# A change to a kernel

A Trainium2 kernel in raw Bass. Each change is traced through the code before it is run; then its result is given, and at the end why.

## The inputs

From the reference program:

~~~python
D_MODEL = 1024
BATCH = 1
SEQ = 256
DEPTH = 2
HEAD_DIM = 64
POOL_WIDTH = D_MODEL // 4
POOL_WINDOWS = (2, 4, 8, 16)
N_POOL_GROUPS = len(POOL_WINDOWS)
POOL_GROUP_DIM = POOL_WIDTH // N_POOL_GROUPS
CONV_WIDTH = (3 * D_MODEL) // 8
CONV_KERNEL = 31
SGU_WIDTH = D_MODEL - POOL_WIDTH - CONV_WIDTH
SGU_HEADS = SGU_WIDTH // HEAD_DIM
CHUNK = 128
D_MIX = POOL_WIDTH + CONV_WIDTH + SGU_WIDTH
D_IN = POOL_WIDTH + 2 * CONV_WIDTH + 2 * SGU_WIDTH
D_FF = ((8 * D_MODEL // 3 + 127) // 128) * 128
N_EXPERTS = 8
TOP_K = 2
D_FF_EXPERT = 7 * D_MODEL // 2
N_MOD = 6
EPS = 1e-6
CTX_LEN = 256
GRID_W = 64
HG_WIDTH = D_MODEL // 2
HG_DIM = 128
HG_HEADS = HG_WIDTH // HG_DIM
CHUNK_2 = 64
DA_WIDTH = D_MODEL // 4
DA_HEADS = 4
DA_V = DA_WIDTH // DA_HEADS
DA_QK = DA_V // 2
DA_QK_WIDTH = DA_HEADS * 2 * DA_QK
Q_BLOCK = 128
ROPE_THETA = 10000.0
ROPE_AXIS_DIM = DA_QK // 2
FT_WIDTH = D_MODEL // 4
FT_GROUPS = 4
MIX_WIDTH = HG_WIDTH + DA_WIDTH + FT_WIDTH
def setup_inputs(seed=0):
    out = dict(first_inputs(seed))
    for name, value in second_inputs(seed + 1).items():
        if name != "x":
            out[name + "_2"] = value
    return out
def setup_inputs(seed=0):
    import zlib
    import numpy as np
    out = dict(_drawn_inputs(seed))
    spreads = {}
    factors = {'conv_b': 5.903,
     'conv_ln_b': 4.011,
     'router_b': 4.011,
     'norm_g_2': 3.037,
     'hg_lb_logits_2': 8.0,
     'hg_onorm_2': 8.0,
     'da_subln_2': 8.0}
    for name, (base, spread) in spreads.items():
        noise = np.random.default_rng([zlib.crc32(name.encode()), seed]).standard_normal(out[name].shape)
        drawn = base * np.exp(spread * noise) if base else spread * noise
        out[name] = __import__('jax').numpy.asarray(drawn.astype(out[name].dtype))
    for name, factor in factors.items():
        out[name] = (out[name] * factor).astype(out[name].dtype)
    return out
~~~

## The kernel

This version passes the check below. Parts that the changes do not touch are left out, as marked.

~~~python
import math
from contextlib import ExitStack
import numpy as np
import concourse.bass as bass
from concourse import mybir
ALU = mybir.AluOpType
ACT = mybir.ActivationFunctionType
F32 = mybir.dt.float32
U8 = mybir.dt.uint8
I32 = mybir.dt.int32
AX_X = mybir.AxisListType.X
P = 128
D = 1024
KC = D // P
SEQ = 256
TX = SEQ // P
# ... lines 17 to 23 left out
FF = 2816
FFC = FF // P
GU = 256
E_ = 8
# ... lines 28 to 31 left out
HEADS = 4
# ... lines 33 to 36 left out
ATT_SCALE = 32 ** -0.5
# ... lines 38 to 41 left out
    def up(self, sem, by=1):
        s = id(sem)
        if self.it is None:
            self.n[s] = self.n.get(s, 0) + by
            return self.n[s]
        assert s in self.per, sem
        self.k[s] = self.k.get(s, 0) + by
        return self.it * self.per[s] + (self.n.get(s, 0) + self.k[s])
    def at(self, sem):
        s = id(sem)
        now = self.n.get(s, 0) + self.k.get(s, 0)
        return now if self.it is None else self.it * self.per[s] + now
# ... lines 54 to 62 left out
GU_MODS = {0: [[], [(1, 0), (1, 1)], [(1, 2)], [(1, 3), (2, 4)], [(1, 4)], [(1, 5), (2, 5)], [(1, 6)], [(1, 7), (2, 6)],
               [(1, 8)], [(1, 9), (2, 7)], [(1, 10), (1, 11)]],
           2: [[(3, 0)], [], [(3, 1)], [], [(3, 2)], [], [(3, 3)], [(3, 4)], [(3, 5)], [], [(3, 6)]]}
DOWN_MODS = {0: [[(2, n)] for n in range(4)], 2: [[(3, n)] for n in range(7, 12)]}
SUM_STEPS = {2: {6: (3, 0), 11: (3, 1), 15: (3, 2)}}
PAIRS = 20
# ... lines 69 to 95 left out
def shape_constants():
# ... lines 97 to 110 left out
    for g, w in enumerate(POOL_WINDOWS):
        for t in range(SEQ):
            lo, hi = max(t - w // 2, 0), min(t + w // 2, SEQ)
# ... lines 114 to 140 left out
def program(nc, a, out, stages):
    ctx = ExitStack()
    with ctx:
# ... lines 144 to 152 left out
        gate_bc = sb("gate_bc", [P, 2, D])
# ... lines 154 to 165 left out
        rows = sb("mod_rows", [P, 512])
# ... lines 167 to 170 left out
        st = sb("stats", [P, 64])
        eps = sb("eps", [P, 1])
        free_marks = sb("free_marks", [1, 16])
        arena = sb("arena", [P, 16384])
        def view(off, *shape):
            n = int(np.prod(shape))
            names = "abcd"[:len(shape)]
            v = arena[:, off:off + n]
            if len(shape) > 1:
                v = v.rearrange(f"p ({' '.join(names)}) -> p {' '.join(names)}",
                                **{c: s for c, s in zip(names[1:], shape[1:])})
            return v
# ... lines 183 to 206 left out
        ybuf = view(12288, 4, D)
        def mod_sums(L, i, g=0):
# ... lines 209 to 216 left out
        hT_flat = hT[:, :, :].rearrange("p k t -> p (k t)")
        mix_flat = mixT[:, :, :].rearrange("p k t -> p (k t)")
        def part(flat, off, *shape):
            n = int(np.prod(shape))
            names = "abcd"[:len(shape)]
            v = flat[:, off:off + n]
            if len(shape) > 1:
                v = v.rearrange(f"p ({' '.join(names)}) -> p {' '.join(names)}",
                                **{c: s for c, s in zip(names[1:], shape[1:])})
            return v
# ... lines 227 to 236 left out
        pick_wT = part(mix_flat, 3008, 2, TX, P)
        router = sb("router", [P, KC, E_])
        router_bias = sb("router_bias", [P, E_])
        rt = part(mix_flat, 3600, 31, TX, E_)
# ... lines 241 to 249 left out
        xn_flat = xn[:, :, :].rearrange("p s n -> p (s n)")
        gate_flat = gate_bc[:, :, :].rearrange("p s n -> p (s n)")
        q_dec = view(12288, 2, 2, HG)
        state = part(mix_flat, 1024, 2, HEADS, P)
        dqk = part(mix_flat, 0, 4, 512)
        bounds = cols[:, 118:134].rearrange("p (d l h) -> p d l h", d=2, l=2)
        bound_cols = sb("bound_cols", [P, 3, 2, HEADS])
        bound_tmp, one_less_bound, lower_bound = (bound_cols[:, i, :, :] for i in range(3))
        dqkT = part(xn_flat, 0, 4, 512)
        o_square = part(xn_flat, 1024, 2, HG)
# ... lines 260 to 265 stand in the diff
            return part(xn_flat, 512 * (i + 1), 4, P)
        near_scores = part(xn_flat, 1024, 2, 2, P)
        dft_tok = part(gate_flat, 0, TX, 512)
        dft_ch = part(gate_flat, 1024, 2, P)
        fu = part(gate_flat, 1280, 512)
        k_dec = part(gate_flat, 0, 2, 2, HG)
        probs = view(14336, 2, 512)
        weights = view(15360, 2, 512)
        wT = part(mix_flat, 0, 2, 4, P)
        od_tok = part(mix_flat, 1024, 4, 256)
        od_square = part(gate_flat, 1792, 256)
# ... lines 277 to 280 left out
        psum = ctx.enter_context(nc.psum_tensor("banks", [P, 8, 512], F32))
# ... lines 282 to 297 left out
        gate_ready = sem("gate_ready")
# ... lines 299 to 305 left out
        dve_link = sem("dve_link")
# ... lines 307 to 328 left out
        hb_done = sem("hb_done")
        down_done = sem("down_done")
        y_gated = sem("y_gated")
        y_squared = sem("y_squared")
# ... lines 333 to 355 left out
        root_ready = sem("root_ready")
# ... lines 357 to 367 left out
        pair_copied = sem("pair_copied")
        pair_added = sem("pair_added")
        weight_sums_made = sem("weight_sums_made")
        tok_sums_made = sem("tok_sums_made")
        landed2 = [sem(f"second_landed{j}") for j in range(SLOTS)]
        freed2 = [sem(f"second_freed{j}") for j in range(SLOTS)]
        def landed_of(L):
            return landed if L < 2 else landed2
        def freed_of(L):
            return freed if L < 2 else freed2
        def slot_of(g, i):
            return {17: 3, 18: 0}.get(i, i % SLOTS) if g == 0 else i % SLOTS
        def cond_of(L, s):
            return 0 if L < 2 else 1 + s
        def mods_of_ffn(L):
            gu, down = GU_MODS.get(L, []), DOWN_MODS.get(L, [])
# ... lines 384 to 389 stand in the diff
            if L in SUM_STEPS:
                return [SUM_STEPS[L][i]] if i in SUM_STEPS[L] else []
            return [(M, n // 4) for M, n in (mods_of_step(L, i - 1) if i else ()) if on_vector(M, n) and n % 4 == 3]
        def sum_bank(L, i):
            return 6 if L == 2 else 2 if i < 11 else 0
        def mods_of_mixer(L):
            return MIXER_MODS.get(L, (None, ()))
# ... lines 397 to 451 left out
        MX, NMX, DEN, RDEN, LAM, HS = (24, 52), (26, 54), (28, 56), (30, 58), 32, 36
# ... lines 453 to 493 left out
        T_OUT = [2, 2, 4, 2]
        slot_k1024 = [w.rearrange("p k n -> p (k n)").rearrange("p (k n) -> p k n", n=D)
# ... lines 496 to 500 left out
        def _(sp):
            c = Count()
            L = 0
            def const_in(dst, src, sem):
                sp.dma_start(dst, src).then_inc(sem, 16)
# ... lines 506 to 508 left out
            def claim(j, it=0, step=0):
                frd = freed_of(L)[j]
                sp.wait_ge(frd, it + (c.at(frd) + step + 1))
            turn = [0, 0]
            uses = {}
            def next_slot():
                g = int(L >= 2)
                turn[g] += 1
                j = slot_of(g, turn[g] - 1)
                uses[g, j] = uses.get((g, j), 0) + 1
                return j
            def plain(src):
                j, k = next_slot(), src.shape[1]
                h = (k + 1) // 2
                claim(j)
                for lo, hi in ((0, h), (h, k)):
                    sp.dma_start(ring[j][:, lo:hi, 0:src.shape[2]], src[:, lo:hi, :]).then_inc(landed_of(L)[j], 16)
                c.up(freed_of(L)[j])
            def mods(loads):
                for M, n in loads:
                    j, (g, r) = next_slot(), divmod(n, 4)
                    mod_at[M, n] = j, uses[int(L >= 2), j]
                    claim(j)
                    for kk in range(2):
                        sp.dma_start(slot_k2048[j][:, kk, :], ada[M][:, 2 * r + kk, g * 2048:(g + 1) * 2048])\
                            .then_inc(landed_of(L)[j], 16)
                    c.up(freed_of(L)[j])
            def ffn(gate, up, down):
                with_gu, with_down = mods_of_ffn(L)
                for b in range(11):
                    j = next_slot()
                    gu_at[L, b] = j, uses[int(L >= 2), j]
                    claim(j)
                    sp.dma_start(ring[j][:, :, 0:GU], gate[:, :, b * GU:(b + 1) * GU]).then_inc(landed_of(L)[j], 16)
# ... lines 543 to 548 stand in the diff
            def moe(batch):
                def expert(e):
                    for s in range(21):
                        j, rank = s % 7, s // 7
                        claim(j, e * 3, rank)
                        if s == SLOTS:
                            sp.wait_ge(x_ready, start_x(1) + TX)
                        if s < 12:
                            u, quarter = divmod(s, 4)
                            for h, w in enumerate((moe_gate, moe_up)):
                                sp.dma_start(slot_wide[j][:, :, h, :],
                                             w[bass.ds(e, 1), :, 2 * quarter:2 * quarter + 2, u * D:(u + 1) * D])\
                                    .then_inc(landed_of(L)[j], 16)
                        elif s < 14:
                            half = s - 12
                            for h, w in enumerate((moe_gate, moe_up)):
                                sp.dma_start(slot_gu[j][:, :, h, :],
                                             w[bass.ds(e, 1), :, 4 * half:4 * half + 4, 3 * D:FFE])\
                                    .then_inc(landed_of(L)[j], 16)
                        else:
                            lo = 4 * (s - 14)
                            for h in range(2):
                                sp.dma_start(slot_k1024[j][:, 2 * h:2 * h + 2, :],
                                             moe_down[bass.ds(e, 1), :, lo + 2 * h:lo + 2 * h + 2, :])\
                                    .then_inc(landed_of(L)[j], 16)
# ... lines 574 to 576 left out
                else:
                    for e in range(E_):
                        expert(e)
                        if e == 3:
                            sp.wait_ge(routed, 1)
# ... lines 582 to 602 left out
            def late_consts():
# ... lines 604 to 612 left out
                sp.wait_ge(pool_cleared, 1)
# ... lines 614 to 628 left out
            for L in stages:
                if L < 2:
                    M, groups = mods_of_mixer(L)
                    with_in = [(M, 4 * g + r) for g in groups for r in range(4)]
                    for s, (lo, w) in enumerate(C1_COLS):
                        if L == s == 0:
                            sp.wait_ge(landed[3], 32)
# ... lines 636 to 646 left out
                else:
                    l = L - 2
                    for j, lo in enumerate(C2_COLS[:SLOTS]):
                        if L == 2:
                            sp.wait_ge(freed[j], c.at(freed[j]) - 3 * E_ * (BATCHES - 1) + 1)
                        plain(w_in2[l][:, :, lo:lo + 512])
                    sp.wait_ge(x_ready, start_x(L))
                    for dst, src in ((dft_tok, a["k_dft_tok"].rearrange("(t p) n -> p t n", p=P)),
# ... lines 655 to 658 left out
                        sp.dma_start(dst, src).then_inc(params2_in, 16)
# ... lines 660 to 665 left out
                if L == 1:
                    over = moe(0)
                    with sp.If(over > 0):
                        for batch in range(1, BATCHES):
                            moe(batch)
                        for j in range(7):
                            sp.wait_ge(freed[j], c.at(freed[j]) + 1)
                if L >= 2:
                    ffn(ffn2_in[L - 2][:, :, 0:FF], ffn2_in[L - 2][:, :, FF:2 * FF], ffn2_down[L - 2])
            for t in range(TX):
                sp.wait_ge(x_ready, start_x(4) - TX + 1 + t)
                sp.dma_start(out[0, t * P:(t + 1) * P, :], x[:, t, :]).then_inc(stored, 16)
            sp.wait_ge(stored, 16 * TX)
        def banks(lo, n=1):
# ... lines 680 to 683 left out
        def _(pe):
            c = Count()
            owed = []
            def tag(ins):
                if owed:
                    ins.then_inc(owed.pop(0), 1)
                return ins
            def pay(bank):
                while owed:
                    tag(pe.matmul(psum[0:1, bank, 510:512], ones[:, 0:1], ones[:, 0:2], start=True, stop=True))
# ... lines 694 to 701 left out
            def take(L):
                j, at = reserve(L)
                pe.wait_ge(landed_of(L)[j], at)
                return j
            def skip(L):
                reserve(L)
            def mods_sum(L, M, g, bank):
                j, use = mod_at[M, 4 * g + 3]
                pe.wait_ge(freed_of(L)[j], use + 1)
# ... lines 711 to 842 left out
            def out_proj1(L, w_out):
                w = [j for j, _ in w_out]
                M, groups = mods_of_mixer(L)
                def rows(t, n, ks):
# ... lines 847 to 923 left out
            def mixer2(L):
# ... lines 925 to 1043 left out
                def gate_part(n, lv):
# ... lines 1045 to 1047 left out
                    elif lv in of:
                        first = 2 * (len(of) * n + of.index(lv))
# ... lines 1050 to 1156 left out
            def ffn(L, T):
                ffT, _ = ff_space(T)
                with_gu, with_down = mods_of_ffn(L)
                waiting = []
                def ride(loads):
                    for M, n in loads:
# ... lines 1163 to 1166 left out
                        if n % 4 == 3:
                            waiting.append((M, n // 4))
                def sum_up(i):
                    for M, g in groups_after(L, i):
                        if L == 0 and i >= 11:
                            pe.wait_ge(hb_done, last_hidden)
                        mods_sum(L, M, g, sum_bank(L, i))
                        waiting.append((M, g))
# ... lines 1175 to 1198 left out
                def turn_cover():
                    pe.wait_ge(hb_done, hidden + 4)
# ... lines 1201 to 1206 left out
                def pair_products(p, j, cc):
                    gate, up = ([ring[j][:, k, h * GU + cc * P:h * GU + (cc + 1) * P] for k in range(KC)] for h in range(2))
                    lo, hi = slice(0, 2 * P), slice(2 * P, 4 * P)
# ... lines 1210 to 1220 left out
                    product(near, lo, gate[0:4], tokens(0, lo), True).then_inc(gu_done, 1)
                    pe.wait_ge(weight_sums_made, 4 * (p + 1))
                    if p == 0:
                        pe.wait_ge(tok_sums_made, 4)
                    tag(product(far, lo, mixed(0), summed(1), True))
                    product(far, hi, up[0:4], summed(3)).then_inc(gu_done, 1)
                    if p == 0:
                        turn_cover()
                    pe.wait_ge(pair_copied, 2 * p + 1)
                    tag(product(near, hi, mixed(1), summed(2)))
                    product(near, lo, gate[4:8], tokens(4, lo)).then_inc(gu_done, 1)
                    pe.wait_ge(pair_added, 2 * p + 1)
                    tag(product(far, lo, mixed(2), tokens(4, hi)))
                    product(far, hi, up[4:8], summed(4)).then_inc(gu_done, 1)
                for b in range(len(js), 11):
                    j = take(L)
                    for cc in range(2):
                        u = 2 * b + cc
                        n = u - first_u
                        if n < 2:
                            pe.wait_ge(hb_done, hidden + (2 * n + 2 if T == 4 else n + 1))
                        else:
                            pe.wait_ge(hb_done, hidden + 4 + n - 1)
                        if T == 4:
# ... lines 1245 to 1247 left out
                            continue
                        for half, dst in enumerate(ff_banks(u, T)):
# ... lines 1250 to 1260 left out
                    owed.append(freed_of(L)[j])
# ... lines 1262 to 1264 left out
                    if s < max(T // 2, 1):
                        if s == 0:
                            pe.wait_ge(cover_copied, c.up(cover_copied))
                        else:
                            pe.wait_ge(gate_ready, c.up(gate_ready))
                        spread(4, diag1 if L == 0 else diag_ffn[:, s, :, :])
                pe.wait_ge(gate_ready, c.up(gate_ready))
# ... lines 1272 to 1277 stand in the diff
                    if n == 0 and kb == 2:
                        pe.wait_ge(hb_done, last_hidden)
                    for t in range(T):
                        if n == 0 and kb == 0 and t == 2:
                            pe.wait_ge(hb_done, last_hidden - 1)
                        if T == 4 and n == 1 and kb == 0 and t >= 2:
                            pe.wait_ge(y_gated, gated + t - 1)
                        bank = down_bank(T, n, t)
                        for k in range(kn):
                            mm = pe.matmul(psum[:, bank, :], ffT[:, 8 * kb + k, t * P:(t + 1) * P], ring[j][:, k, :],
# ... lines 1288 to 1294 left out
                        if kb == 2:
                            mm.then_inc(down_done, 1)
# ... lines 1297 to 1300 left out
                    owed.append(freed_of(L)[j])
                    sum_up(11 + s)
                    ride(with_down[s])
                if L == 0:
                    warm(4, 0)
                    turn_tile(0, 2)
                    warm(2, 0)
                    turn_tile(1, 4)
# ... lines 1309 to 1316 stand in the diff
                                   start=(k == 0), stop=(k == KC - 1))
                    if k < KC - 1:
                        tag(mm)
                mm.then_inc(logits, 1)
            def route_positions():
                pe.wait_ge(selected, c.up(selected))
                sel = [rt[:, SEL, t, :] for t in range(TX)]
# ... lines 1324 to 1340 left out
            def scatter(done=scattered):
# ... lines 1342 to 1346 left out
                for t in range(TX):
                    for ab in range(2):
                        for n in range(2):
                            rows = slice(64 * n, 64 * n + 64)
# ... lines 1351 to 1353 left out
            def moe(batch):
# ... lines 1355 to 1359 left out
                def expert(half, first=False, last=False):
                    here = set()
                    def arrived(n):
                        if n not in here:
                            here.add(n)
                            pe.wait_ge(landed[n % 7], c.up(landed[n % 7], 32))
# ... lines 1366 to 1387 left out
                    def down(s):
# ... lines 1389 to 1459 left out
            for L in stages:
# ... lines 1461 to 1464 left out
                if L == 1:
# ... lines 1466 to 1474 left out
                    pe.wait_ge(gate_ready, c.up(gate_ready))
# ... lines 1476 to 1487 left out
        YS, YR = 8, 16
        BN, AGG, VR = 8, 14, 18
        PC_, CC_ = 20, 24
        junk_of = {0: view(0, D), 1: view(14080, D), "down": view(7552, D), "moe": view(15360, D), 2: view(11264, D)}
# ... lines 1492 to 1494 left out
        def _(act):
            c = Count()
            def link(ins, sem=None):
                sem = sem or act_link
                ins.then_inc(sem, 1)
                act.wait_ge(sem, c.up(sem))
# ... lines 1501 to 1514 left out
            def square(src, junk, at, done=ss_ready):
                act.activation(junk, src, ACT.Square, accum_out=st[:, at:at + 1]).then_inc(done, 1)
                act.wait_ge(done, c.up(done))
# ... lines 1518 to 1524 left out
            def y_square(done, t, n, bank):
                act.wait_ge(done, c.up(done))
                square(psum[:, bank, :], junk_of[2][:, 0:512], YS + 2 * t + n, y_squared)
                first = st[:, YS + 2 * t:YS + 2 * t + 1]
                if n == 0:
                    act.activation(first, first, ACT.Identity, bias=eps[:, :], scale=1.0 / D)
                else:
                    act.activation(st[:, YR + t:YR + t + 1], st[:, YS + 2 * t + 1:YS + 2 * t + 2], ACT.Sqrt, bias=first,
                                   scale=1.0 / D).then_inc(root_ready, 1)
# ... lines 1534 to 1553 left out
            def mixer1(L):
# ... lines 1555 to 1578 left out
                for j in range(2):
                    ins = act.activation(mixT[:, j, 0:SEQ], psum[:, j, 0:SEQ], ACT.Copy,
                                         scale=cols[:, 96 + 2 * L + j:97 + 2 * L + j])
# ... lines 1582 to 1590 left out
                for ch in range(CC):
                    g, b = 96 + 10 + 3 * L + ch, 96 + 16 + 3 * L + ch
                    ins = act.activation(mixT[:, 2 + ch, 0:SEQ], conv_y[:, ch, :], ACT.Silu,
                                         bias=cols[:, b:b + 1], scale=cols[:, g:g + 1])
# ... lines 1595 to 1597 left out
            def mixer2(L):
# ... lines 1599 to 1605 left out
                def attention(u):
                    if u < units:
# ... lines 1608 to 1611 left out
                        for m in range(2):
                            ins = act.activation(probs[:, m, 0:N], psum[:, 2 + 2 * (u % 2) + m, 0:N], ACT.Exp,
                                                 bias=st[:, NMX[u % 2] + m:NMX[u % 2] + m + 1], scale=ATT_SCALE,
                                                 accum_out=st[:, DEN[u % 2] + m:DEN[u % 2] + m + 1])
                        ins.then_inc(attn_exp, 1)
                    if 0 <= u - 2 < units:
                        act.wait_ge(attn_wT, c.up(attn_wT))
                        n = 4 if (u - 2) // HEADS < TX else 2
                        act.activation(wT[:, (u - 2) % 2, 0:n, :].rearrange("p k q -> p (k q)"),
                                       psum[:, 6, 0:n * P], ACT.Copy).then_inc(attn_wT_sb, 1)
                    if 3 <= u < units + 3 and (u - 3) % HEADS == HEADS - 1:
                        act.wait_ge(attn_o, c.up(attn_o, HEADS))
                        act.activation(od_tok[:, (u - 3) // HEADS, :], psum[:, 7, 0:256], ACT.Copy).then_inc(attn_o_sb, 1)
# ... lines 1625 to 1636 left out
                act.activation(st[:, LAM:LAM + 2], st[:, LAM:LAM + 2], ACT.Exp).then_inc(lam_exp, 1)
# ... lines 1638 to 1662 left out
                def heads_root(width):
                    act.wait_ge(head_ss, c.up(head_ss))
                    act.activation(st[:, HS:HS + 4 * W], st[:, HS:HS + 4 * W], ACT.Sqrt, bias=eps[:, :], scale=1.0 / width)\
                        .then_inc(root_ready, 1)
# ... lines 1667 to 1684 left out
                for n, step in enumerate(SCAN):
                    if n:
                        for d in range(2):
                            act.wait_ge(kd_turned[d], c.up(kd_turned[d]))
                            act.activation(kd_tok[:, d, :], turn_bank(d), ACT.Copy).then_inc(kd_ready[d], 1)
# ... lines 1690 to 1725 left out
            def ffn(L, T):
                ffT, sg = ff_space(T)
# ... lines 1728 to 1744 left out
                def pair_silu(p):
                    near, far = psum[:, 2 * (p % 2), 0:2 * P], psum[:, 2 * (p % 2) + 1, 0:2 * P]
                    act.wait_ge(gu_done, c.up(gu_done))
                    if p:
                        act.wait_ge(hb_done, hidden_at[L] + 4 + p)
                    act.activation(pair_tmp[:, 0, :], near, ACT.Copy).then_inc(pair_copied, 1)
                    act.wait_ge(gu_done, c.up(gu_done))
                    act.activation(pair_tmp[:, 1, :], far, ACT.Copy).then_inc(pair_copied, 1)
# ... lines 1753 to 1756 left out
                    act.wait_ge(pair_added, 2 * p + 2)
# ... lines 1758 to 1775 left out
                        copy_gate(b - loads, 4)
                for s in range(1 if L == 2 else len(DOWN)):
                    copy_groups(11 + s)
                if L == 0:
                    c.up(down_done, 4)
                    for t in range(TX):
                        x_root(t, junk_of["down"])
# ... lines 1783 to 1788 stand in the diff
                    if L == 2:
                        for s in range(1, len(DOWN)):
                            copy_groups(11 + s)
                        act.wait_ge(mods_ready, c.up(mods_ready))
                    for t in range(T):
                        y_square(down_done, t, 1, down_bank(T, 1, t))
                        if L == 2:
                            if t >= 2:
                                norm_copy(3, 0, t - 2, 6)
                            x_root(t, junk_of[2])
            def moe(batch):
                def upper_half():
                    act.wait_ge(gathered, c.up(gathered, 2))
                    for k in range(KC // 2, KC):
                        ins = act.activation(ex_hT[:, k, :], psum[:, 4 + k // 2, (k % 2) * 2 * CAP:(k % 2 + 1) * 2 * CAP],
                                             ACT.Identity, bias=shift_col(1, 1, k, 0), scale=acol[:, 1, 1, 0, k:k + 1])
                    ins.then_inc(ex_act, 2)
                upper_half()
                def expert(half, last=False):
# ... lines 1808 to 1811 left out
                    if half and not last:
# ... lines 1813 to 1865 left out
        def _(dve):
# ... lines 1867 to 1870 left out
            def link(ins, sem=None):
                sem = sem or dve_link
                ins.then_inc(sem, 1)
                dve.wait_ge(sem, c.up(sem))
            def mods_to_columns(M, groups, bank):
                for g in groups:
                    lo = turned_at(M, g)
                    at = lambda ap: ap.rearrange("p (b q) s -> p q b s", q=4)
                    bias = cols[:, 134 + 48 * M + 16 * g:134 + 48 * M + 16 * (g + 1)].rearrange("p (n o) -> p n o", o=1)
# ... lines 1880 to 1884 left out
            def mods_begin(L, M, n):
                g, r = divmod(n, 4)
                j, use = mod_at[M, n]
                dve.wait_ge(landed_of(L)[j], 32 * use)
                if last_load[0] is not None:
                    given_back, at, last_group = last_load[0]
                    dve.wait_ge(given_back, at)
# ... lines 1892 to 1894 left out
            def mods_part(L, M, n, kk, i, h):
                g, r = divmod(n, 4)
                j, use = mod_at[M, n]
# ... lines 1898 to 1906 left out
                if kk and (i, h) == (len(conds) - 1, 1):
                    ins.then_inc(freed_of(L)[j], 1)
# ... lines 1909 to 1945 left out
            def inverse(at):
                dve.wait_ge(root_ready, c.up(root_ready))
# ... lines 1948 to 1977 left out
            def normed_add(t):
                inverse(YR + t)
                STT(x[:, t, :], ybuf[:, t, :], st[:, YR + t:YR + t + 1], x[:, t, :], ALU.mult, ALU.add).then_inc(x_ready, 1)
                c.up(x_ready)
# ... lines 1982 to 2064 left out
            def mixer2(L):
# ... lines 2066 to 2116 left out
                four = lambda ap: ap.rearrange("p (h n) -> p h n", h=HEADS)
# ... lines 2118 to 2266 left out
            def ffn(L, T):
                ffT, sg = ff_space(T)
                sg_tok, hb_tok = cover_space(T)
                def token_sums():
# ... lines 2271 to 2273 left out
                    TT(tok_sums[1], at(0, 1), at(0, 0), ALU.subtract).then_inc(tok_sums_made, 1)
                    dve.wait_ge(tok_sums_made, 1)
                    TT(tok_sums[2], at(4, 1), tok_sums[1], ALU.subtract).then_inc(tok_sums_made, 1)
                    dve.wait_ge(tok_sums_made, 2)
                    TT(tok_sums[4], at(4, 0), tok_sums[2], ALU.subtract).then_inc(tok_sums_made, 1)
                def weight_sums(p):
                    j, use = gu_at[L, cover_loads(T) + p // 2]
                    if p % 2 == 0:
                        dve.wait_ge(landed_of(L)[j], 32 * use)
                    at = lambda k0, h: ring[j][:, k0:k0 + 4, h * GU + p % 2 * P:h * GU + (p % 2 + 1) * P]
                    one, two, four = (weight_sum(p, n) for n in range(3))
                    TT(one, at(0, 1), at(4, 1), ALU.add).then_inc(weight_sums_made, 1)
                    TT(at(0, 1), at(0, 0), at(0, 1), ALU.subtract).then_inc(weight_sums_made, 1)
                    dve.wait_ge(weight_sums_made, 4 * p + 1)
                    TT(two, one, at(0, 0), ALU.subtract).then_inc(weight_sums_made, 1)
                    dve.wait_ge(weight_sums_made, 4 * p + 3)
                    TT(four, at(4, 0), two, ALU.subtract).then_inc(weight_sums_made, 1)
# ... lines 2291 to 2298 left out
                def pair_sums(p):
# ... lines 2300 to 2302 left out
                    lo, hi = slice(0, 2 * P), slice(2 * P, 4 * P)
                    q, cross, second, first = (pair_tmp[:, n, :] for n in range(4))
                    mods_between(p, slice(0, 2))
                    dve.wait_ge(pair_copied, 2 * p + 2)
                    TT(cross, cross, far[:, hi], ALU.add).then_inc(pair_added, 1)
# ... lines 2308 to 2310 left out
                    TT(q, q, near[:, hi], ALU.add).then_inc(dve_link, 1)
# ... lines 2312 to 2315 left out
                    dve.wait_ge(pair_added, 2 * p + 1)
                    TT(second, q, far[:, lo], ALU.add).then_inc(pair_added, 1)
                    TT(cross, cross, q, ALU.add)
                    link(TT(q, q, far[:, hi], ALU.add))
                    TT(ffT[:, 2 + p, lo], first, q, ALU.mult)
                    dve.wait_ge(silu_done, c.up(silu_done))
                    TT(ffT[:, 2 + p, hi], second, cross, ALU.mult).then_inc(hb_done, 1)
                for n in range(4):
# ... lines 2324 to 2326 left out
                    TT(hb_tok[:, n, :], sg_tok[:, n, :], psum[:, n, GU:2 * GU], ALU.mult).then_inc(hb_done, 1)
# ... lines 2328 to 2330 left out
                if T == 4:
                    TT(tok_sums[3], hT[:, 4:8, 2 * P:4 * P], hT[:, 0:4, 2 * P:4 * P], ALU.subtract).then_inc(tok_sums_made, 1)
                def lower_bounds(step):
                    lo, hi = bounds[:, :, 0, :], bounds[:, :, 1, :]
                    if step == 0:
                        link(TT(bound_tmp, lo, hi, ALU.max))
                        TT(lo, lo, bound_tmp, ALU.subtract)
                        TT(hi, hi, bound_tmp, ALU.subtract).then_inc(bounds_exp_in, 1)
                    else:
                        dve.wait_ge(bounds_exp, 1)
                        link(TT(bound_tmp, lo, hi, ALU.add))
# ... lines 2342 to 2347 stand in the diff
                            mods_half(L, M, n, kk)
                if T == 4:
                    for p in range(PAIRS):
                        pair_sums(p)
                    for i in range(11, 14):
                        vector_mods(i, slice(None))
                else:
                    vector_mods(cover_loads(T) - 1, slice(0, 1))
                    for u in range(2 * cover_loads(T), FFC):
                        if L == 2 and u in (12, 16):
# ... lines 2358 to 2369 stand in the diff
                    for t in range(T):
                        gate_half(down_done, t, 0, down_bank(T, 0, t))
                    for i in (14, 15):
                        vector_mods(i, slice(None))
                if groups:
                    dve.wait_ge(mods_turned, c.up(mods_turned, len(groups)))
                for M in sorted({M for M, _ in groups}):
# ... lines 2377 to 2380 left out
                if L != 2:
                    dve.wait_ge(gate_ready, c.up(gate_ready, max(T // 2, 1)))
                    for t in range(T):
                        step(down_done, t, 0, down_bank(T, 0, t))
                for t in range(T):
                    step(down_done, t, 1, down_bank(T, 1, t))
                    if L >= 2:
                        normed_add(t)
# ... lines 2389 to 2395 left out
            def route():
# ... lines 2397 to 2406 left out
                bias = router_bias[:, :].rearrange("p (o e) -> p o e", o=1).to_broadcast((P, TX, E_))
# ... lines 2408 to 2411 left out
                TT(R0(DIFF), rt[:, TOP, :, 1:2], rt[:, TOP, :, 0:1], ALU.subtract).then_inc(route_exp_in, 1)
# ... lines 2413 to 2420 left out
                TT(R(SEL), R(SEL1), R(SEL2), ALU.add).then_inc(selected, 1)
# ... lines 2422 to 2437 left out
            def moe(batch):
# ... lines 2439 to 2515 left out
                else:
                    dve.wait_ge(gate_ready, c.up(gate_ready))
# ... lines 2518 to 2589 left out
def build(nc, a, out, stages=(0, 1, 2, 3)):
# ... lines 2591 to 2610 left out
~~~

## The check

Each version is built for the chip and then run in the instruction-level simulator with its race detector on. The run must end, and the outputs must be finite and agree with the reference within bounds. A version can fail by a data race, a semaphore race, a deadlock, NaN or inf, wrong values, a read of memory that it has not written, or a refusal by the build. The simulator fills memory that was never written with NaN and refuses most reads of bytes that still belong to an earlier tile.

## Change 1, to the kernel above

~~~diff
--- before.py
+++ after.py
@@ -260,6 +260,13 @@
         pair_tmp = view(11264, 4, 2 * P)
         tok_sums = {1: part(mix_flat, 0, 4, 2 * P), 2: part(mix_flat, KC * P, 4, 2 * P), 4: part(mix_flat, 2 * KC * P, 4, 2 * P),
                     3: hT[:, 0:4, 2 * P:4 * P]}
+        HALF = FFC // 2
+        down_sums = [part(mix_flat, 0, 3, 2, 512), part(hT_flat, 0, 3, 2, 512), part(mix_flat, 0, 3, 2, 512),
+                     part(hT_flat, 0, 3, 2, 512), part(mix_flat, 0, 3, 2, 512), part(xn_flat, 0, 3, 1, 512)]
+        hidden_sums = {1: view(6144, HALF, P), 2: view(6144 + HALF * P, HALF, P), 4: view(14336, HALF, P)}
+        p1_tok = view(14336 + HALF * P, 512)
+        c_tok = view(9216, TX, D)
+        prod_tok = part(hT_flat, 3072, D)
         def weight_sum(p, i):
             if p % 2 == 0:
                 return part(*((mix_flat, 3072), (mix_flat, 3584), (xn_flat, 0))[i], 4, P)
@@ -384,6 +391,10 @@
             return gu + [[]] * (11 - len(gu)), down + [[]] * (6 - len(down))
         def mods_of_step(L, i):
             return sum(mods_of_ffn(L), [])[i]
+        PAIR_BANK = {1: 2, 6: 3, 2: 4, 5: 5, 3: 7, 7: 0, 4: 1}
+        down_at = {}
+        def pairs_in(s):
+            return range(2 * s, min(2 * s + 2, HALF))
         mod_at, summed_at = {}, {}
         gu_at, filled_at, hidden_at, gu_before = {}, {}, {}, {}
         def groups_after(L, i):
@@ -543,6 +554,16 @@
                     sp.dma_start(ring[j][:, :, GU:512], up[:, :, b * GU:(b + 1) * GU]).then_inc(landed_of(L)[j], 16)
                     c.up(freed_of(L)[j])
                     mods(with_gu[b])
+                if L == 3:
+                    for s in range(6):
+                        j, k, n = next_slot(), 2 * s, len(pairs_in(s))
+                        down_at[s] = j, uses[1, j]
+                        claim(j)
+                        for h in range(2):
+                            sp.dma_start(slot_k1024[j][:, 2 * h:2 * h + n, :], down[:, HALF * h + k:HALF * h + k + n, :])\
+                                .then_inc(landed_of(L)[j], 16)
+                        c.up(freed_of(L)[j])
+                    return
                 for s, (n, kb) in enumerate(DOWN):
                     plain(down[:, kb * 8:min(kb * 8 + 8, FFC), n * 512:(n + 1) * 512])
                     mods(with_down[s])
@@ -1272,6 +1293,39 @@
                 c.up(hb_done, 4 + FFC - first_u)
                 last_hidden = c.at(hb_done)
                 gated = T_OUT[L]
+                def pair_product(m, s, p, first, last):
+                    j, i = down_at[s][0], p - 2 * s
+                    lo, hi = slice(0, P), slice(P, 2 * P)
+                    a = {1: ffT[:, p, lo], 2: ffT[:, HALF + p, lo], 4: ffT[:, HALF + p, hi], 7: ffT[:, p, hi],
+                         3: hidden_sums[4][:, p, :], 5: hidden_sums[1][:, p, :], 6: hidden_sums[2][:, p, :]}[m]
+                    w = {1: slot_k1024[j][:, i, 0:512], 2: slot_k1024[j][:, 2 + i, 0:512], 3: slot_k1024[j][:, 2 + i, 512:D],
+                         7: slot_k1024[j][:, i, 512:D], 5: down_sums[s][:, 0, i, :], 6: down_sums[s][:, 1, i, :],
+                         4: down_sums[s][:, 2, i, :]}[m]
+                    return pe.matmul(psum[:, PAIR_BANK[m], :], a, w, start=first, stop=last)
+                if L == 3:
+                    late = []
+                    for s in range(6):
+                        take(L)
+                        pe.wait_ge(weight_sums_made, 4 * PAIRS + 4 * (s + 1))
+                        if s >= 4:
+                            late += [(s, p) for p in pairs_in(s)]
+                            continue
+                        for p in pairs_in(s):
+                            pe.wait_ge(tok_sums_made, 4 + 4 * (p + 1))
+                            for m in PAIR_BANK:
+                                if p == 0 and m in (7, 4):
+                                    pe.wait_ge(hb_done, last_hidden - (m == 7))
+                                mm = tag(pair_product(m, s, p, p == 0, False))
+                        owed.append(freed_of(L)[down_at[s][0]])
+                    pe.wait_ge(tok_sums_made, 4 + 4 * HALF)
+                    for m in PAIR_BANK:
+                        for s, p in late:
+                            mm = pair_product(m, s, p, False, p == HALF - 1)
+                            if p < HALF - 1:
+                                tag(mm)
+                        mm.then_inc(down_done, 1)
+                    pay(6)
+                    return
                 for s, (n, kb) in enumerate(DOWN):
                     j = take(L)
                     kn = min(8, FFC - 8 * kb)
@@ -1309,8 +1363,6 @@
                     warm(1, 0)
                     tile_in()
                     tile_in()
-                if L == 3:
-                    pay(6)
             def route_logits(t):
                 for k in range(KC):
                     mm = pe.matmul(psum[:, 0, t * E_:(t + 1) * E_], hT[:, k, t * P:(t + 1) * P], router[:, k, :],
@@ -1783,6 +1835,18 @@
                     act.wait_ge(mods_ready, c.up(mods_ready))
                     for t in range(TX):
                         norm_copy(1, 0, t, (2, 4)[t])
+                elif L == 3:
+                    act.wait_ge(down_done, c.up(down_done))
+                    act.activation(p1_tok, psum[:, PAIR_BANK[1], :], ACT.Copy).then_inc(pair_copied, 1)
+                    for i, (t, n) in enumerate(((0, 0), (0, 1), (1, 1), (1, 0))):
+                        act.wait_ge(pair_added, 2 * PAIRS + i + 1)
+                        square(c_tok[:, t, n * 512:(n + 1) * 512], junk_of[2][:, 0:512], YS + 2 * t + i % 2, y_squared)
+                        first = st[:, YS + 2 * t:YS + 2 * t + 1]
+                        if i % 2 == 0:
+                            act.activation(first, first, ACT.Identity, bias=eps[:, :], scale=1.0 / D)
+                        else:
+                            act.activation(st[:, YR + t:YR + t + 1], st[:, YS + 2 * t + 1:YS + 2 * t + 2], ACT.Sqrt, bias=first,
+                                           scale=1.0 / D).then_inc(root_ready, 1)
                 else:
                     for t in range(T):
                         y_square(down_done, t, 0, down_bank(T, 0, t))
@@ -2342,6 +2406,64 @@
                         link(dve.reciprocal(bound_tmp, bound_tmp))
                         link(TT(one_less_bound, lo, bound_tmp, ALU.mult))
                         link(TS(lower_bound, one_less_bound, -1.0, 1.0, ALU.mult, ALU.add))
+                def hidden_pair(p):
+                    lo, hi = slice(0, P), slice(P, 2 * P)
+                    dve.wait_ge(hb_done, hidden_at[L] + 4 + p + HALF - 3)
+                    a11, a21, a12, a22 = ffT[:, p, lo], ffT[:, p, hi], ffT[:, HALF + p, lo], ffT[:, HALF + p, hi]
+                    one, two, four = (hidden_sums[n][:, p, :] for n in (1, 2, 4))
+                    TT(one, a21, a22, ALU.add).then_inc(tok_sums_made, 1)
+                    TT(a21, a11, a21, ALU.subtract).then_inc(tok_sums_made, 1)
+                    dve.wait_ge(tok_sums_made, 4 + 4 * p + 1)
+                    TT(two, one, a11, ALU.subtract).then_inc(tok_sums_made, 1)
+                    dve.wait_ge(tok_sums_made, 4 + 4 * p + 3)
+                    TT(four, a12, two, ALU.subtract).then_inc(tok_sums_made, 1)
+                def down_weights(s):
+                    j, use = down_at[s]
+                    dve.wait_ge(landed_of(L)[j], 32 * use)
+                    if 2 <= s < 5:
+                        given_back, used = down_at[s - 2]
+                        dve.wait_ge(freed_of(L)[given_back], used + 1)
+                    n = len(pairs_in(s))
+                    b11, b12, b21, b22 = (slot_k1024[j][:, 2 * h:2 * h + n, at:at + 512] for h in range(2) for at in (0, 512))
+                    one, two, four = (down_sums[s][:, i, :, :] for i in range(3))
+                    made = 4 * PAIRS + 4 * s
+                    TT(one, b12, b11, ALU.subtract).then_inc(weight_sums_made, 1)
+                    TT(b12, b22, b12, ALU.subtract).then_inc(weight_sums_made, 1)
+                    dve.wait_ge(weight_sums_made, made + 1)
+                    TT(two, b22, one, ALU.subtract).then_inc(weight_sums_made, 1)
+                    dve.wait_ge(weight_sums_made, made + 3)
+                    TT(four, two, b21, ALU.subtract).then_inc(weight_sums_made, 1)
+                def down_outputs():
+                    u2 = rows[:, :]
+                    u3, u4 = prod_tok[:, 0:512], prod_tok[:, 512:D]
+                    bank = lambda m: psum[:, PAIR_BANK[m], :]
+                    c_of = lambda t, n: c_tok[:, t, n * 512:(n + 1) * 512]
+                    def gate(t, n, made):
+                        dve.wait_ge(pair_added, 2 * PAIRS + made)
+                        return TT(ybuf[:, t, n * 512:(n + 1) * 512], c_of(t, n), gate_bc[:, 0, n * 512:(n + 1) * 512], ALU.mult)
+                    c.up(down_done, 2 * sum(T_OUT[m] for m in stages if m in (0, 2)) - c.at(down_done))
+                    arrived = lambda: dve.wait_ge(down_done, c.up(down_done))
+                    dve.wait_ge(pair_copied, 2 * PAIRS + 1)
+                    arrived()
+                    arrived()
+                    link(TT(u2, p1_tok, bank(6), ALU.add))
+                    arrived()
+                    TT(c_of(0, 0), p1_tok, bank(2), ALU.add).then_inc(pair_added, 1)
+                    arrived()
+                    link(TT(u4, u2, bank(5), ALU.add))
+                    gate(0, 0, 1)
+                    arrived()
+                    TT(c_of(0, 1), u4, bank(3), ALU.add).then_inc(pair_added, 1)
+                    link(gate(0, 1, 2))
+                    normed_add(0)
+                    arrived()
+                    TT(c_of(1, 1), u4, bank(7), ALU.add).then_inc(pair_added, 1)
+                    link(TT(u3, u2, bank(7), ALU.add))
+                    gate(1, 1, 3)
+                    arrived()
+                    TT(c_of(1, 0), u3, bank(4), ALU.subtract).then_inc(pair_added, 1)
+                    link(gate(1, 0, 4))
+                    normed_add(1)
                 def vector_mods(i, which):
                     for M, n in [at for at in mods_of_step(L, i) if on_vector(*at)][which]:
                         for kk in range(2):
@@ -2358,12 +2480,22 @@
                             lower_bounds((12, 16).index(u))
                         dve.wait_ge(silu_done, c.up(silu_done))
                         TT(ffT[:, u, :], sg[:, u % 2, :], ff_banks(u, T)[1], ALU.mult).then_inc(hb_done, 1)
+                        if L == 3 and u >= HALF:
+                            hidden_pair(u - HALF)
+                        if L == 3 and u == 17:
+                            down_weights(0)
                         if u % 2 == 0:
                             vector_mods(u // 2 - 1, slice(1, None))
                         elif u < FFC - 1:
                             vector_mods(u // 2, slice(0, 1))
                     for i in range(10, 11 + len(DOWN)):
                         vector_mods(i, slice(None))
+                if L == 3:
+                    dve.wait_ge(gate_ready, c.up(gate_ready))
+                    for s in range(1, 6):
+                        down_weights(s)
+                    down_outputs()
+                    return
                 groups = [(M, n // 4) for loads in sum(mods_of_ffn(L), []) for M, n in loads if n % 4 == 3]
                 if L == 2:
                     dve.wait_ge(gate_ready, c.up(gate_ready, T // 2))
~~~

### Trace

1. The diff by hunk.
 - Views: `down_sums` in mix_flat, hT_flat, xn_flat; `hidden_sums` at arena 6144, 7552 and 14336; `p1_tok` at 15744; `c_tok` at 9216; `prod_tok` at hT_flat 3072.
 - `PAIR_BANK`, `down_at`, `pairs_in`.
 - SP: for L=3, six loads of paired K chunks, two DMAs each, into `slot_k1024`.
 - PE: seven products in banks 2,3,4,5,7,0,1, replacing the DOWN loop; `pay(6)` moves.
 - ACT: `p1_tok` copy, four squares from `c_tok`.
 - DVE: `hidden_pair`, `down_weights`, `down_outputs`, an early return. Semaphores: tok_sums_made, weight_sums_made, pair_copied, pair_added, down_done, freed2.

2. Is the algebra right? A11 = `ffT[:, p, lo]`, A12 = `ffT[:, HALF + p, lo]`, A21 and A22 use `hi`. The sums are S1=A21+A22, S3=A11-A21 (over A21), S2=S1-A11, S4=A12-S2. Weights: T1=B12-B11, T3=B22-B12 (over B12), T2=B22-T1, T4=T2-B21. The products are A11·B11, A12·B21, S4·B22, A22·T4, S1·T1, S2·T2, S3·T3. Outputs: P1+P2; U2=P1+P6; U4=U2+P5; C12=U4+P3; C22=U4+P7; C21=U2+P7-P4. This is the Winograd form, every sign correct. In `pair_product`, key 7 reads `ffT[:, p, hi]` and `slot[:, i, 512:D]`, both overwritten by then with S3 and T3, and no other product reads A21 or B12.

3. Indices. `pairs_in(0)`=0,1; `pairs_in(4)`=8,9; `pairs_in(5)`=10 only. For s=5 the loads fill slot rows 0 and 2, `b21` reads row 2, and `down_sums[5]` has width 1 in the third dim. K chunks are k..k+n and 11+k..; 11+10=21 is the last. Shapes agree.

4. In-place order in `hidden_pair`. `one` reads a21, the next DVE instruction overwrites it. The Trainium skill's Vector page says the next op starts only once the pipe has emptied, so the earlier read is over. `two` reads `one` after `tok_sums_made >= 4+4p+1`, `four` after `+3`. The base 4 is the four L=2 token sums. At p=0 the values are 5 to 8, at p=10 they are 45 to 48; PE's last wait is 4+44=48.

5. Does `hidden_pair` wait for the right ffT? For T=2 the four cover tiles are two token tiles by two loads, so units start at u=4; unit u's increment is hidden+4+(u-3). For u=11+p this is p+8, and the code has p+HALF-3=p+8. Chunks 0..3 come from the cover instead, so who orders them? PE waits `cover_copied` at s==0 of the b loop, before later units' products. The silu_done for u=11 follows those products, so the DVE read and the overwrite come after. The same chain puts `spread`'s reads of `diag_ffn` and the cover's tokens before any write of hidden_sums, wherever they lie.

6. Arena overlap. The exact `ff_space` is left out; ffT for T=2 needs 22·256=5632 and sg 512, which ends at 6144 if packed from 0. hidden_sums cover 6144..8960, c_tok 9216..11264, junk 11264..11776, ybuf rows 0 and 1 12288..14336, hidden_sums[4] 14336..15744, p1_tok 15744..16256 of 16384. These are disjoint.

7. hT and mix reuse. `down_weights(0)` writes mix_flat at u=17, long after the output projection read mixT. `down_weights(1)` writes hT_flat 0..3072 after the loop's `silu_done` for u=21, so all unit products reading hT have been made. `prod_tok` at 3072..4096 meets neither. xn's transposes preceded the units.

8. Weight counts and slots. weight_sums_made is 4·20=80 after L=2; s=0 gives 81..84, s=5 ends at 104, and PE waits 80+4(s+1). The buffers alternate, so s=2 needs s=0's readers: DVE waits `freed >= used+1`. PE appends s=0's freed after its loop and `tag` puts it on s=1's first matmul, which needs only weights(1). Likewise s=4 needs s=2's freed, on s=3's first matmul. s=5 writes xn and has no wait. Is there a cycle? Weights(4) need PE in s=3, which needs weights(3), which need s=2's first matmul; no cycle. PE runs nothing for s=4 before the late pass, but weights(5) do not depend on it.
 Loads: down s=0 takes the slot of gu b=7, freed on b=8's first tagged matmul, before DVE blocks at u=17. s=5 takes s=1's slot. SP moves on.

9. PSUM. Unit n waits for one cover bank (`n + 1`) when T=2, so units alternate over banks 0 and 1, u=20 in 0 and u=21 in 1. At p=0 key 7 (bank 0) waits last_hidden-1 and key 4 (bank 1) last_hidden. Banks 4 and 5 took the gate spread and are closed by PE's `gate_ready` wait. Banks 2, 3 and 7 have no live reader by then. Each bank gets start once, at p=0, and no other group opens there, so no first_mm clears a live sum. `ff_banks` itself is left out.

10. down_done. L=0 gives 4 and L=2 gives 8, so the base is 12; DVE sets its count with 2·(2+4)=12. ACT counted 4+8. The seven increments come in the order 1,6,2,5,3,7,4, as 13..19. ACT copies bank 2 at 13. DVE: u2 at 14 with pair_copied 41, P2 at 15, P5 at 16, P3 at 17, P7 at 18, P4 at 19. Every reader follows its bank's last matmul, and PE is then in other banks. Each DVE op has one PSUM input, as the PSUM page requires; p1_tok is in SBUF.

11. Tail links. pair_added is 40 after L=2 (two per pair). The four c_tok writes make 41..44; gate and ACT wait the same numbers. u2, u4, u3 are linked before use. ACT's slots: t=0 uses YS, YS+1; t=1 takes n=1 first into YS+2, then YS+3; the mean is a sum, so order is free. The Identity result is followed by a square whose completion is awaited before Sqrt reads it. root_ready gets two increments and normed_add waits twice, t=0 then 1; x_ready gets its two.

12. Early returns. L=3 has no mods, so skipped `ride`, `sum_up` and groups hold nothing; `y_gated` is waited on only for T=4. `owed` is empty at `pay(6)`, since s=3's freed went on the first late matmul. DVE lines 2389 to 2395 are left out. A remaining doubt is `hidden_at[3]`, whose writer is not printed; a dictionary keyed by L suggests one entry per stage. Rounding grows slightly, as in L=2's products.

13. Weighing: no fault found. The riskiest access is the DVE overwrite of cover chunks 0..3 in ffT, closed by PE's `cover_copied` wait in the b loop. The forecast is that the version passes, with residual doubt over unprinted layouts.

Verdict before the run: it passes the check (chance of passing: 83 in 100).

### Result

The version passed the check. It also gave the right result on a Trainium2 chip.

## Why change 1 passed

A near version failed with a data race:

~~~text
PsumBankConflict: PSUM bank conflict (core 0): DVE READ(banks) and the earlier PE WRITE(banks) both use PSUM bank 3, partitions 0-31, and nothing orders them: the earlier instruction is PE instruction #9304 and engine DVE is only synchronized with PE instructions through #9303.
Prior Instruction I-14424 :  PE Matmult out=[dt.float32@banks_set+1536:[[4096, 128], [1, 512]]] in=[dt.float32@sb_mixT_set+1024:[[4096, 128], [1, 512]], dt.float32@sb_arena_set+8576:[[16384, 128], [1, 128]]] start_tensor_calc=False stop_tensor_calc=False tile_size=(128, 128) tile_position=(0, 0) 
[cut]
~~~

From that version to this one:

~~~diff
--- before.py
+++ after.py
@@ -2442,4 +2442,5 @@
                         dve.wait_ge(pair_added, 2 * PAIRS + made)
                         return TT(ybuf[:, t, n * 512:(n + 1) * 512], c_of(t, n), gate_bc[:, 0, n * 512:(n + 1) * 512], ALU.mult)
+                    c.up(down_done, 2 * sum(T_OUT[m] for m in stages if m in (0, 2)) - c.at(down_done))
                     arrived = lambda: dve.wait_ge(down_done, c.up(down_done))
                     dve.wait_ge(pair_copied, 2 * PAIRS + 1)
~~~

The fragile place is DVE's count of `down_done`. By the base in the added line, stages 0 and 2 have already raised the semaphore by 12 when L=3 reuses it. DVE's own counter is below 12 at the L=3 tail: the added line acts only on that counter and it removed the race, though the DVE lines that leave the counter low are not printed. The added `c.up(down_done, 2 * sum(T_OUT[m] for m in stages if m in (0, 2)) - c.at(down_done))` sets the base to 2·(2+4)=12, so the seven calls of `arrived()` wait for 13 to 19, one per `mm.then_inc(down_done, 1)` in the order of `PAIR_BANK`: banks 2, 3, 4, 5, 7, 0, 1.

Without that line the run reports a DVE read of bank 3 against PE #9304, with DVE synchronized only through #9303. Bank 3 is product 6, the second in the order, and `link(TT(u2, p1_tok, bank(6), ALU.add))` is the read that matches. The `pair_copied` wait still follows product 1 through ACT, which likely explains why #9303 was covered and the next instruction was not. The operand `arena+8576` of PE #9304 is `hidden_sums[2]` at p=8 (6144+1408+1024), and `mixT+1024` is `down_sums[4][:, 1, 0, :]`: a matmul of the late pass. The rule, one wait value per producing increment, comes from the code and the message.

The trace in hindsight. The forecast was right. Step 10 decided it: base 12, increments 13 to 19, each read after its bank's last matmul; recounted, these hold, and they name the very line whose absence raced. Step 8's 80 to 104 and step 4's 45 to 48 also recount.

Step 9 is false in "Unit n waits for one cover bank (`n + 1`) when T=2": the code uses that wait only for `n < 2`; later units wait `hidden + 4 + n - 1`. Step 4 overstates the Vector page, which adds that a next op that is not held starts earlier; that page alone does not show that the read of `a21` is over before the overwrite. Step 8's "which needs only weights(1)" leaves out the `tok_sums_made` wait for p=2, which does no harm because DVE makes all the hidden sums before weights(1).

Steps 5, 6 and 9 lean on the left-out `cover_loads`, `ff_space` and `ff_banks`; step 12 on the unprinted `hidden_at`. The pass settles those doubts for the simulator, and the chip run gave the right result.

To carry over. When a stage replaces its consumer loop on a semaphore shared with earlier stages, recompute each consuming engine's count from the increments already made, and match every new wait value to the matmul that closes the bank it guards.
